# A change to a kernel

A Trainium2 kernel in Tile. Each change is traced through the code before it is run; then its result is given, and at the end why.

## The inputs

From the reference program:

~~~python
D_MODEL = 1024
BATCH = 1
SEQ = 256
DEPTH = 2
N_MIXERS = 4
EPS = 1e-6
Q_BLOCK = 128
CHUNK = 128
MLA_HEADS = 8
MLA_NOPE = 128
MLA_ROPE = 64
MLA_V = 128
MLA_Q_LORA = 384
MLA_KV_LORA = 256
ROPE_THETA = 10000.0
DIFF_HEADS = 8
DIFF_HD = D_MODEL // (2 * DIFF_HEADS)
MLSTM_HEADS = 8
MLSTM_QK = D_MODEL // 2 // MLSTM_HEADS
MLSTM_V = D_MODEL // MLSTM_HEADS
RET_HEADS = D_MODEL // 256
RET_QK = 256
RET_V = 2 * D_MODEL // RET_HEADS
FFN_HIDDEN = 2816
CONV_W = 3
DEPTH_2 = 1
HEAD_DIM = 64
MOBA_HEADS = 8
MOBA_BLOCK = 256
MOBA_TOPK = 3
DSA_HEADS = 8
DSA_MAX_TOPK = 256
IDX_HEADS = 8
IDX_DIM = 64
N_GROUPS = 4
EXPERTS_PER_GROUP = 8
N_EXPERTS = N_GROUPS * EXPERTS_PER_GROUP
EXPERT_TOPK = 2
EXPERT_FF = 512
DISPATCH_BLOCK = 256
Q_CHUNK = 128
RMS_EPS = 1e-6
NEG = -1e30
MOBA_WIDTH = MOBA_HEADS * HEAD_DIM
DSA_WIDTH = DSA_HEADS * HEAD_DIM
IDX_SCALE = (IDX_HEADS * IDX_DIM) ** -0.5
IN_COLS = sum(IN_SIZES)
SPLIT_POINTS = tuple(int(v) for v in np.cumsum(IN_SIZES)[:-1])
def setup_inputs(seed=0):
    out = dict(first_inputs(seed))
    for name, value in second_inputs(seed + 1).items():
        if name != "x":
            out[name + "_2"] = value
    return out
def setup_inputs(seed=0):
    import zlib
    import numpy as np
    out = dict(_drawn_inputs(seed))
    spreads = {}
    factors = {'ffn_conv_b': 3.262,
     'diff_subln_g': 3.859,
     'g_mix_2': 4.96,
     'g_ffn_2': 4.033,
     'b_group_2': 8.0,
     'b_expert_2': 8.0,
     'g_final_2': 2.836}
    for name, (base, spread) in spreads.items():
        noise = np.random.default_rng([zlib.crc32(name.encode()), seed]).standard_normal(out[name].shape)
        drawn = base * np.exp(spread * noise) if base else spread * noise
        out[name] = __import__('jax').numpy.asarray(drawn.astype(out[name].dtype))
    for name, factor in factors.items():
        out[name] = (out[name] * factor).astype(out[name].dtype)
    return out
~~~

## The kernel

This version passes the check below. Parts that the changes do not touch are left out, as marked.

~~~python
import itertools
import math
from contextlib import ExitStack, contextmanager
import numpy as np
import concourse.bass as bass
import concourse.tile as tile
from concourse import mybir
from concourse._compat import with_exitstack
FT = mybir.dt.float32
FR = mybir.dt.float32r
BF = mybir.dt.bfloat16
I32 = mybir.dt.int32
U32 = mybir.dt.uint32
AF = mybir.ActivationFunctionType
OP = mybir.AluOpType
AX = mybir.AxisListType
SB, KB = 4, 2
SLOTS = "eewww1ww023"
D = 1024
T = 256
# ... lines 21 to 24 left out
IDX_SCALE = 512 ** -0.5
# ... lines 26 to 47 left out
class Net:
# ... lines 49 to 65 left out
    def ps(self, shape=(512,)):
        return self.t(self.pp, (512,), FT, "ps", 8)
# ... lines 68 to 87 left out
    def wsplit(self, raw, n, *where, eng=None):
        hi, lo = self.pair(n, *where)
        v = lambda x: x
        if len(raw.shape) > 2:
            sh = raw.shape[1:]
            if len(sh) == 2:
                v = lambda x: x.rearrange("p (a b) -> p a b", a=sh[0])
            else:
                v = lambda x: x.rearrange("p (a b c) -> p a b c", a=sh[0], b=sh[1])
        self.nc.scalar.activation(v(hi), raw, AF.Copy)
        (eng or self.nc.vector).tensor_sub(v(lo), raw, v(hi).bitcast(FT))
        return hi, lo
    def mm3(self, out, a, b, start, stop):
        mm = self.nc.tensor.matmul
        mm(out, a[0], b[0], start=start, stop=False)
        mm(out, a[0], b[1], start=False, stop=False)
        mm(out, a[1], b[0], start=False, stop=stop)
    def bcast(self, pool, src, n=D, tag="gb"):
        t = self.t(pool, (n,), FT, tag, 1)
        self.nc.sync.dma_start(t, src.partition_broadcast(128))
        return t
    def newton(self, ssq, n):
        v = self.nc.vector
        x = self.small(n)
        v.tensor_scalar(x, ssq, 2.0 ** 26 / 128, EPS * 2.0 ** 26, op0=OP.mult, op1=OP.add)
        y = self.small(n)
        t = self.small(n)
        v.tensor_scalar(y.bitcast(I32), x.bitcast(I32), -0.5, float(0x5F3759DF - 2 ** 31), op0=OP.mult, op1=OP.add)
        for i in range(3):
# ... lines 117 to 121 left out
            v.scalar_tensor_tensor(y, t, -3.0 * (1, 4, 256)[i], y, op0=OP.add, op1=OP.mult)
        return y
    def rsqrt(self, ssq, n):
        v = self.nc.vector
        x, q, y, t = [self.small(n) for _ in range(4)]
        self.nc.scalar.activation(q, ssq, AF.Sqrt, scale=1.0 / 128, bias=self.eps)
        v.tensor_scalar(x, ssq, 1.0 / 128, EPS, op0=OP.mult, op1=OP.add)
# ... lines 129 to 131 left out
        v.tensor_scalar(t, t, -0.5, 1.5, op0=OP.mult, op1=OP.add)
        v.tensor_mul(y, y, t)
        return y
    def rstd_begin(self, s):
        self.nc.vector.tensor_scalar(s[:, 2:3], s[:, 0:1], EPS, None, op0=OP.add)
    def root(self, s):
        self.nc.scalar.activation(s[:, 4:5], s[:, 1:2], AF.Sqrt, bias=s[:, 2:3])
        self.nc.vector.tensor_scalar(s[:, 3:4], s[:, 1:2], s[:, 2:3], -0.5, op0=OP.add, op1=OP.mult)
    def rstd_end(self, s, rooted=False):
# ... lines 141 to 146 left out
        v.scalar_tensor_tensor(y, t, 1.5, y, op0=OP.add, op1=OP.mult)
        return y
    def square(self, p, s, i, j=None):
        j = self.t(self.dp, (512,), BF, "junk", 1) if j is None else j
        self.nc.scalar.activation(j, p, AF.Square, scale=1.0 / 32.0, accum_out=s[:, i:i + 1])
# ... lines 152 to 157 left out
    def settled(self):
        with ExitStack() as s:
            for x in self.after:
                s.enter_context(self.tc.issue_after(x))
            yield
    def evac(self, ps, hi, lo):
        a = self.nc.scalar.activation(hi, ps, AF.Copy)
        d = self.nc.vector.tensor_sub(lo, ps, hi.bitcast(FT))
        return a.ins, d.ins
    def transposed(self, y, n, hi, lo, b):
        for k0 in range(0, n, 4):
            m = min(4, n - k0)
            p = self.ps()
            for k in range(m):
                self.nc.tensor.transpose(p[:, k * 128:(k + 1) * 128], y[:, (k0 + k) * 128:(k0 + k + 1) * 128], self.ident)
            pv = p.rearrange("p (k t) -> p k t", k=4)[:, :m]
            sl = lambda x: x[:, k0:k0 + m, b * 128:(b + 1) * 128]
            x = self.evac(pv, sl(hi), sl(lo))
# ... lines 176 to 178 left out
    def gain(self, src, eng=None):
        self.gp = self.t(self.dp, (D,), FT, "gain", 1)
# ... lines 181 to 183 left out
    def gained(self, b, eng):
        w = [self.t(self.np, (512,), FT, f"nu{n}", 2) for n in range(2)]
        for n in range(2):
            if eng[n]:
                sl = slice(n * 512, (n + 1) * 512)
# ... lines 189 to 192 left out
    def diag(self, r):
        dg = self.t(self.np, (128,), FT, "dg", 2)
        self.nc.vector.tensor_scalar(dg, self.ident, r, None, op0=OP.mult)
        return dg
    def turned(self, w, dg):
        q = [self.ps().rearrange("p (k t) -> p k t", k=4) for _ in range(2)]
# ... lines 199 to 201 left out
    def spun(self, w, r):
        self.nc.vector.tensor_scalar(w[0], w[0], r, None, op0=OP.mult)
        self.nc.scalar.activation(w[1], w[1], AF.Copy, scale=r)
        q = [self.ps().rearrange("p (k t) -> p k t", k=4) for _ in range(2)]
        for k in range(8):
            self.nc.tensor.transpose(q[k // 4][:, k % 4], w[k // 4][:, k % 4 * 128:(k % 4 + 1) * 128], self.ident)
        return q
    def hi(self, q, xT, b, i):
        return self.nc.scalar.activation(xT[0][:, 4 * i:4 * i + 4, b * 128:(b + 1) * 128], q[i], AF.Copy)
    def lo(self, q, xT, b, i):
        sl = lambda x: x[:, 4 * i:4 * i + 4, b * 128:(b + 1) * 128]
        return self.nc.vector.tensor_sub(sl(xT[1]), q[i], sl(xT[0]).bitcast(FT))
    def both(self, q, xT, b):
        for i in range(2):
            a, d = self.hi(q, xT, b, i), self.lo(q, xT, b, i)
        self.after = [x.ins for x in (self.pool_ins, a, d)]
    def first(self, gnext):
        nc = self.nc
        xT = self.xt()
        with self.phase("np") as self.np, self.ordered():
            self.table(AF.Sqrt)
            s = [self.small(8) for _ in range(2)]
            w, dg = [], []
            for b in range(2):
                for i, p in enumerate(self.halves(self.h[:, b])):
# ... lines 227 to 235 left out
    def finish(self, accs, g, gnext, work, steady=True):
        nc, v, h = self.nc, self.nc.vector, self.h
        sl = [slice(0, 512), slice(512, 1024)]
# ... lines 239 to 244 left out
        with self.ordered():
            sa, sh, u = [[self.small(8) for _ in range(2)] for _ in range(2)] + [[[None, None], [None, None]]]
            def mul(b, n):
                u[b][n] = self.t(self.np, (512,), FT, f"nu{n}", 2)
                v.tensor_mul(u[b][n], accs[b][n], g[:, sl[n]])
            def add(b, r, n):
                v.scalar_tensor_tensor(h[:, b, sl[n]], u[b][n], r, h[:, b, sl[n]], op0=OP.mult, op1=OP.add)
# ... lines 252 to 258 left out
            for n in range(2):
                add(0, r3, n)
# ... lines 261 to 274 left out
            for i in range(2):
                self.hi(q0, xT, 0, i)
                early(xT, 0, i, 0)
                add(1, r2, i)
                self.square(h[:, 1, sl[i]], sh[1], i)
            w1 = self.gained(1, (nc.gpsimd, nc.gpsimd))
            for i in range(2):
                self.lo(q0, xT, 0, i)
# ... lines 283 to 290 left out
            for i in range(2):
                a = self.hi(q1, xT, 1, i)
                early(xT, 1, i, 0)
                d = self.lo(q1, xT, 1, i)
                early(xT, 1, i, 1)
            self.after = [x.ins for x in (self.pool_ins, a, d)]
        with self.settled():
# ... lines 298 to 303 left out
    def out_split(self, k, *where, eng=None):
        _, tiles, pieces, *_ = self.o
        pieces[k] = self.wsplit(tiles[k // 4][:, (k % 4) * D:(k % 4 + 1) * D], D, *where, eng=eng)
    def out_mm(self, ks, bs=(0, 1), ns=(0, 1)):
        aT, _, pieces, accs, done = self.o
        ks = list(ks)
        if not accs:
            accs.extend(self.acc() for _ in range(2))
        for b in bs:
            for n in ns:
                for k in ks:
                    a = [x[:, k, b * 128:(b + 1) * 128] for x in aT]
                    self.mm3(accs[b][n], a, [x[:, n * 512:(n + 1) * 512] for x in pieces[k]], k == 0, k == 7)
# ... lines 317 to 339 left out
    def setup(self):
# ... lines 341 to 344 left out
        keep = lambda shape, tag, dt=FT: self.t(self.cp, shape, dt, tag, 1)
# ... lines 346 to 348 left out
        self.h = self.t(self.hp, (2, D), FT, "h", 1)
# ... lines 350 to 352 left out
        c = self.t(self.cp, (C_PM,), FT, "consts", 1)
        nc.sync.dma_start(c, self.ins["consts"][:, :C_PM])
        nc.sync.dma_start(self.h[:, 1], xv[:, 1])
        self.dense, self.perm = self.t(self.dp, (C_N - C_COS,), FT, "dense", 1), self.t(self.dp, (128,), FR, "perm", 1)
        self.ranks = self.t(self.dp, (2, 128), BF, "ranks", 1)
        self.ident, self.io = c[:, C_ID:C_ID + 128], c[:, C_IO:C_IO + 128]
# ... lines 359 to 362 left out
    def pipe(n, *stages, drain=()):
        state = {}
        for t in range(n + len(stages) - 1):
            if 0 <= t - n < len(drain):
                drain[t - n]()
            for lag, stage in enumerate(stages):
                if 0 <= t - lag < n:
                    state[t - lag] = stage(t - lag, state.get(t - lag))
    def late_consts(self):
        raw = self.t(self.lp, (3, 128), FT, "raw", 1)
        for t, at, n in ((raw.rearrange("p a b -> p (a b)"), C_PM, 384), (self.dense, C_COS, C_N - C_COS)):
            self.nc.sync.dma_start(t, self.ins["consts"][:, at:at + n])
        self.nc.gpsimd.tensor_copy(self.perm, raw[:, 0])
# ... lines 376 to 388 stand in the diff
        self.nc.gpsimd.memset(z, 0.0)
        for j in range(2):
            r = slice(64 * (1 - j), 64 * (1 - j) + 64)
            for x in out[j]:
                self.nc.gpsimd.tensor_copy(x[r], z[r])
        return out
    def rope_split(self, ps, out):
        v = self.nc.vector
        u = self.A((T,), "ru")
        def put(w):
            v.tensor_add(u, u, w)
            for j, (hi, lo) in enumerate(out):
                r = slice(64 * j, 64 * j + 64) if len(out) > 1 else slice(0, 128)
                self.nc.scalar.activation(hi[r], u[r], AF.Copy)
                v.tensor_sub(lo[r], u[r], hi[r].bitcast(FT))
        return self.rope_from(ps, u, True, put)
# ... lines 405 to 411 stand in the diff
        nc.gpsimd.tensor_mul(u, u, self.cos)
        def finish():
            p2 = self.ps()[:, :T]
            for i in range(2):
                nc.tensor.matmul(p2, self.perm, q[i], start=i == 0, stop=i == 1)
            w = self.A((T,), "rw", bufs=1)
# ... lines 418 to 427 stand in the diff
    def mla_begin(self):
        nc = self.nc
        w = lambda n: self.ins[n][0]
        t = [self.t(self.wp, (4096,), FT, "w", self.NW) for _ in range(2)]
        self.lat_w, self.lat = t, {}
        for j in range(4):
            for t, name, n in zip(self.lat_w, ("mla_w_dq", "mla_w_dkv"), (384, 320)):
                nc.sync.dma_start(t[:, 2 * j * n:2 * (j + 1) * n].rearrange("p (k n) -> p k n", k=2), w(name)[j * 256:(j + 1) * 256].rearrange("(k p) n -> p k n", p=128))
        self.gl = self.bcast(self.lp, w("mla_q_norm_g"), 384, "gq"), self.bcast(self.lp, w("mla_kv_norm_g"), 256, "gk")
        tu, _ = self.wload(w("mla_w_ukv").rearrange("(k p) n -> p k n", p=128), (2, 2048))
# ... lines 438 to 440 left out
    def mla_split(self, j, *where):
        out = []
        for i, n in ((0, 768), (1, 640)):
            raw = self.lat_w[i][:, j * n:(j + 1) * n]
            hi, lo = where[i] if len(where) > i else self.pair(n)
            self.nc.scalar.activation(hi, raw, AF.Copy)
            self.nc.vector.tensor_sub(lo, raw, hi.bitcast(FT))
            out.append((hi, lo))
        self.lat[j] = out
    def mla(self, xT):
        nc, ins, A = self.nc, self.ins, self.A
# ... lines 452 to 456 left out
        with self.phase("mla") as self.ap:
# ... lines 458 to 460 left out
            accs = [self.acc() for _ in range(2)]
            def latent(b, js):
                for j in js:
                    for kk in range(2):
                        k = 2 * j + kk
                        a = [x[:, k, b * 128:(b + 1) * 128] for x in xT]
                        for i, n in ((0, 384), (1, 320)):
                            self.mm3(accs[b][i][:, :n], a, [x[:, kk * n:(kk + 1) * n] for x in self.lat[j][i]], k == 0, k == 7)
# ... lines 469 to 478 left out
            def kv_split(q, k, eng=None):
                kvp[q, k] = self.wsplit(tu[:, k * 2048 + q * 1024:k * 2048 + (q + 1) * 1024], 1024, eng=eng)
# ... lines 481 to 486 left out
            def normed(b):
                v = nc.vector
                aq, ak = accs[b]
                s, x, q, y1, t = [self.small(2) for _ in range(5)]
                y = ys[:, b]
                nc.scalar.activation(y[:, 384:640], ak[:, :256], AF.Square, accum_out=s[:, 1:2], scale=math.sqrt(384 / 256))
                nc.scalar.activation(y[:, :384], aq[:, :384], AF.Square, accum_out=s[:, 0:1])
                nc.scalar.activation(q, s, AF.Sqrt, scale=1.0 / 384.0, bias=self.eps)
                v.tensor_scalar(x, s, 1.0 / 384.0, EPS, op0=OP.mult, op1=OP.add)
# ... lines 496 to 498 left out
                v.scalar_tensor_tensor(y1, t, -3.0, y1, op0=OP.add, op1=OP.mult)
                v.scalar_tensor_tensor(y[:, 384:640], ak[:, :256], y1[:, 1:2], gk, op0=OP.mult, op1=OP.mult)
                v.scalar_tensor_tensor(y[:, :384], aq[:, :384], y1[:, 0:1], gq, op0=OP.mult, op1=OP.mult)
                for z in range(2):
                    nc.scalar.activation(y[:, 640 + 64 * z:704 + 64 * z], ak[:, 256:320], AF.Copy)
                return y
            def turned(b, y):
                self.transposed(y[:, 384:640], 2, ck[0], ck[1], b)
                nc.tensor.transpose(pkr[:, b * 128:(b + 1) * 128], y[:, 640:768], self.ident)
                return self.transposed(y, 3, cq[0], cq[1], b)
            def value(q, b):
                p = self.ps()
                for k in range(2):
                    wv = [x.rearrange("p (h c) -> p h c", h=4)[:, :, 128:] for x in kvp[q, k]]
                    self.mm3(p.rearrange("p (h c) -> p h c", h=4), [x[:, k, b * 128:(b + 1) * 128] for x in ck], wv, k == 0, k == 1)
# ... lines 514 to 520 left out
            with self.settled():
# ... lines 522 to 526 left out
            for q in range(2):
# ... lines 528 to 532 left out
                for hh in range(4):
                    p = self.ps()
                    for k in range(2):
                        self.mm3(p[:, :T], [x[:, hh * 256:hh * 256 + 128] for x in kvp[q, k]], [x[:, k, :] for x in ck], k == 0, k == 1)
                    self.evac(p[:, :T], *[x[:, 4 * q + hh] for x in kn])
                self.evac(value(q, 1), *[x[:, 1, q * 512:(q + 1) * 512] for x in v])
            scale = 192 ** -0.5
            oT = self.xt()
            cur = {}
            def project(hd, _):
                q, pr, jj = hd // 4, hd // 2 % 2, hd % 2
                tv = tq[q][:, :2304].rearrange("p (k h c) -> p k h c", k=3, h=4)
                if jj == 0:
                    with self.settled():
                        wr = self.wsplit(tv[:, :, 2 * pr:2 * pr + 2, 128:], 384, self.ap, "r", 1)
                        cur["nope"] = self.wsplit(tv[:, :, 2 * pr:2 * pr + 2, :128], 768)
                    qr = self.pair(T, self.ap, "qr", 2)
                    p = self.ps()[:, :T]
                    for k in range(3):
                        self.mm3(p, [x[:, k * 128:(k + 1) * 128] for x in wr], [x[:, k, :] for x in cq], k == 0, k == 2)
                    cur["qr"] = qr
                    rope = self.rope_split(p, [qr])
                p = self.ps()[:, :T]
                for k in range(3):
                    self.mm3(p, [x[:, k * 256 + jj * 128:k * 256 + (jj + 1) * 128] for x in cur["nope"]], [x[:, k, :] for x in cq], k == 0, k == 2)
                qn = self.pair(T, self.ap, "qn", 2)
                self.evac(p, *qn)
                if jj == 0:
                    rope()
                return qn, cur["qr"]
            def scores(hd, st):
                qn, qr = st
                sc = self.ps().rearrange("p (b k) -> p b k", b=2)
                for b in range(2):
                    bs = slice(b * 128, (b + 1) * 128)
                    self.mm3(sc[:, b], [x[:, bs] for x in qn], [x[:, hd] for x in kn], True, False)
                    self.mm3(sc[:, b], [x[:, bs] for x in qr], kr[hd % 2], False, True)
                mx = self.small(2)
                nc.vector.reduce_max(mx, sc, axis=AX.X)
                nc.vector.tensor_scalar(mx, mx, -scale, None, op0=OP.mult)
                pb = A((2, T), "P", bufs=2)
                sm = self.small(2)
                for b in range(2):
                    nc.scalar.activation(pb[:, b], sc[:, b], AF.Exp, scale=scale, bias=mx[:, b:b + 1], accum_out=sm[:, b:b + 1])
# ... lines 577 to 582 left out
            def values(hd, pT):
                po = self.ps()[:, :T]
                for kb in range(2):
                    self.mm3(po, [x[:, kb, hd * 128:(hd + 1) * 128] for x in v], [x[:, kb] for x in pT], kb == 0, kb == 1)
                self.evac(po, oT[0][:, hd], oT[1][:, hd])
            step = lambda k: lambda: self.out_step(k)
            self.out_begin(oT, w("mla_w_o"))
            self.pipe(8, project, scores, lambda hd, pb: self.att_T(pb, True), values, drain=(step(0), step(1), step(2)))
        return self.proj_out(self.to_ffn(ins["norm_g"][0, 1], ins["norm_g"][1, 0]))
    def split_tiles(self, n, tag, bufs=1):
        return [self.A((n,), tag + x, FR, bufs) for x in ("", "l")]
    def att_T(self, pr, split=False):
        pt = self.ps().rearrange("p (k q) -> p k q", k=2)
        for b in range(2):
            for kb in range(2):
                self.nc.tensor.transpose(pt[:, kb, b * 128:(b + 1) * 128], pr[b][:, kb * 128:(kb + 1) * 128], self.ident)
# ... lines 599 to 603 left out
        self.nc.scalar.activation(pT, pt, AF.Copy)
        return pT
    def bproj(self, out, w, xT, sl=slice(0, T), ks=range(8)):
        for k in ks:
            self.mm3(out[:, sl], [x[:, k * 128:(k + 1) * 128] for x in w], [x[:, k, sl] for x in xT], k == 0, k == 7)
    def aproj_part(self, p, pc, xT, b, ks):
        for k in ks:
            a = [x[:, k, b * 128:(b + 1) * 128] for x in xT]
            self.mm3(p[b], a, [x[:, (k % 2) * 512:(k % 2 + 1) * 512] for x in pc[k // 2]], k == 0, k == 7)
    def aproj_head(self, t, n=3):
        with self.settled():
            pc = [self.wsplit(t[0][:, j * 1024:(j + 1) * 1024], 1024) for j in range(n)]
        def early(xT, b, i, lo):
            self.begun = self.begun or (self.acc(), pc)
            for k in range(4 * i, min(4 * i + 4, 2 * n)):
                for j in range(2 - lo):
                    w = pc[k // 2][j][:, (k % 2) * 512:(k % 2 + 1) * 512]
                    self.nc.tensor.matmul(self.begun[0][b], xT[lo][:, k, b * 128:(b + 1) * 128], w, start=k + j + lo == 0, stop=False)
        return [t], early
    def aproj(self, tw, xT, out):
        split = lambda j: self.wsplit(tw[:, j * 1024:(j + 1) * 1024], 1024)
# ... lines 625 to 629 left out
        for j in range(len(pc), 4):
            with self.settled():
# ... lines 632 to 636 left out
    def chunk(self, tw, n, c):
        return self.wsplit(tw[:, :8 * n].rearrange("p (k n) -> p k n", k=8)[:, :, c * 128:(c + 1) * 128], 1024)
# ... lines 639 to 645 left out
    def diff(self, xT):
        nc, ins, A = self.nc, self.ins, self.A
        wq = ins["diff_w_qkv"][0].rearrange("(k p) n -> p k n", p=128)
        scale = 0.125
        with self.phase("lag") as lag:
            end = self.to_ffn(ins["norm_g"][1, 1], ins["g_mix_2"][0], lag)
            self.diff_heads(xT, wq, scale, lag)
            return self.proj_out(end, 5)
    def diff_heads(self, xT, wq, scale, lag):
        nc, ins, A = self.nc, self.ins, self.A
        with self.phase("diff") as self.ap:
# ... lines 657 to 659 left out
            with self.settled():
                nc.vector.tensor_scalar(sg, sg, 1.0 - LAM_INIT, None, op0=OP.mult)
                l2 = self.small(2)
                lq = lp.rearrange("p (a b) d -> p a b d", b=2)
                nc.vector.tensor_mul(lq[:, :, 0], lq[:, :, 0], lq[:, :, 1])
                nc.vector.reduce_sum(l2, lq[:, :, 0], axis=AX.X)
                nc.scalar.activation(l2, l2, AF.Exp)
                nc.vector.scalar_tensor_tensor(nlam, l2[:, 1:2], -LAM_INIT, l2[:, 0:1], op0=OP.add, op1=OP.subtract)
            v = A((2, D), "v")
            for n in range(2):
# ... lines 670 to 676 stand in the diff
                    cur["k"] = self.wload(wq[:, :, 1024 + q * 512:1024 + (q + 1) * 512], (8, 512))[0]
# ... lines 678 to 687 stand in the diff
                nc.scalar.activation(qq, p, AF.Copy)
                bias = A((2, T), "bias", bufs=2)
                with self.settled():
                    nc.gpsimd.tensor_scalar(bias, self.const(C_DIST, 512).rearrange("p (b k) -> p b k", b=2), -(2.0 ** -(hd + 1)) / scale, None, op0=OP.mult)
                return qq, kp, bias
# ... lines 693 to 706 stand in the diff
                    pa.append((s, sm, rc))
                self.positive = pa[1][1][:, 0:1]
                return pa
            def differ(pa):
                for s, sm, rc in pa:
                    nc.vector.reciprocal(rc, sm)
                    nc.vector.tensor_scalar(rc[:, 1:2], rc[:, 1:2], nlam, None, op0=OP.mult)
                    nc.vector.tensor_scalar(s[:, 0], s[:, 0], rc[:, 0:1], None, op0=OP.mult)
                    nc.vector.scalar_tensor_tensor(s[:, 0], s[:, 1], rc[:, 1:2], s[:, 0], op0=OP.mult, op1=OP.add)
                return [x[0][:, 0] for x in pa]
            group = {hd: (g, n) for g, n in ((0, 3), (3, 3), (6, 2)) for hd in range(g, g + n)}
            def values(hd, pT):
                g, n = group[hd]
                if hd == g:
# ... lines 721 to 723 left out
                for b in range(2):
                    for kb in range(2):
                        nc.tensor.matmul(po[:, b], pT[:, kb, b * 128:(b + 1) * 128], v[:, kb, hd * 128:(hd + 1) * 128], start=kb == 0, stop=kb == 1)
                nc.scalar.activation(o[:, :, hd - g], po, AF.Copy)
                for b in range(2):
                    j = self.t(self.dp, (512,), BF, "junk", 1)
                    i = b * n + hd - g
                    nc.scalar.activation(j[:, :128], o[:, b, hd - g], AF.Square, accum_out=s8[:, i:i + 1])
# ... lines 732 to 737 left out
            def put(p, at):
                hi, lo = [at(x) for x in oT]
                a = nc.scalar.activation(hi, p, AF.Copy, scale=sg)
                d = nc.vector.scalar_tensor_tensor(lo, p, sg, hi.bitcast(FT), op0=OP.mult, op1=OP.subtract)
                return a.ins, d.ins
            def turn(g):
# ... lines 744 to 746 left out
                for b in range(2):
                    p = self.ps()
                    for hh in range(n):
                        nc.tensor.transpose(p[:, hh * 128:(hh + 1) * 128], o[:, b, hh], self.ident)
                    self.after = put(p[:, :n * 128].rearrange("p (h t) -> p h t", h=n), lambda x: x[:, g:g + n, b * 128:(b + 1) * 128])
# ... lines 752 to 785 left out
                values(7, pT[7])
                turn(3)
                normed(6)
                mm(2)
                turn(6)
                self.out_mm((3, 4, 5, 6, 7), (0,))
    def masked_scores(self, q, kp, mask):
        nc, A = self.nc, self.A
        scale = 0.125
# ... lines 795 to 804 stand in the diff
            ss.append(s)
        nc.vector.tensor_scalar(mx, mx, -scale, None, op0=OP.mult)
        for j in range(2):
            for b in range(2):
                i = 2 * j + b
                nc.scalar.activation(ss[j][:, seg[b]], ss[j][:, seg[b]], AF.Exp, scale=scale, bias=mx[:, i:i + 1], accum_out=sm[:, i:i + 1])
        nc.vector.reciprocal(rc, sm)
        for j in range(2):
            for b in range(2):
                i = 2 * j + b
                nc.vector.tensor_scalar(ss[j][:, seg[b]], ss[j][:, seg[b]], rc[:, i:i + 1], None, op0=OP.mult)
        return ss
    def masked_T(self, ss):
        out = []
        for s in ss:
            pt = self.ps()
            for i in range(3):
                self.nc.tensor.transpose(pt[:, i * 128:(i + 1) * 128], s[:, i * 128:(i + 1) * 128], self.ident)
            pT = self.A((384,), "hpT", bufs=3)
            self.nc.scalar.activation(pT, pt[:, :384], AF.Copy)
            out.append(pT)
        return out
    def masked_values(self, pTs, v, pr, oT):
        po = self.ps()
        for j in range(2):
            cs = slice((2 * pr + j) * 64, (2 * pr + j + 1) * 64)
            r = slice(64 * j, 64 * j + 64)
# ... lines 832 to 850 left out
    def hyb_heads(self, xT, oTs):
        nc, A, load = self.nc, self.A, self.hyb_load
        wi = self.ins["w_in_2"][0].rearrange("(k p) n -> p k n", p=128)
        with self.phase("hatt") as self.ap:
            def qhead(tw, m, later=False):
                t = A((T,), "hq", bufs=6)
                p = self.ps()[:, :T]
                self.bproj(p, self.chunk(tw, 512, m), xT)
                return t, self.rope_from(p, t, later)
            def khead(tw, m, later=False):
                p = self.ps()[:, :T]
                self.bproj(p, self.chunk(tw, 512, m), xT)
# ... lines 863 to 869 stand in the diff
                vs.append(v)
            value_proj(1024)
            tw = load(3072, 512)
            def proj_idx(m):
                t, fin = qhead(tw, m, True)
                qi.append(t)
                return fin
            late = []
            for m in range(4):
                late.append(proj_idx(m))
                if m:
# ... lines 881 to 907 stand in the diff
            def index(b, sums):
                nk = 128 * (b + 1)
# ... lines 910 to 925 stand in the diff
                            nc.vector.scalar_tensor_tensor(ac, rz, wiv[:, b, hd:hd + 1], ac, op0=OP.mult, op1=OP.add)
                nc.vector.tensor_add(ac, ac, cs)
                def select(r):
                    if r < 8:
                        m8 = self.small(8)
                        nc.vector.max(m8, ac)
                        nc.vector.match_replace(ac, m8, ac, -3.0e38)
                        return
                    nc.vector.tensor_scalar(ac, ac, -1.0e38, None, op0=OP.is_lt)
                    nc.vector.tensor_scalar(ac, ac, -NEG, NEG, op0=OP.mult, op1=OP.add)
# ... lines 936 to 938 left out
            def project(i, _):
# ... lines 940 to 945 left out
                kp, f1 = khead(tws[z][0], pr, True)
# ... lines 947 to 959 left out
                return q, kp
# ... lines 961 to 976 left out
    def gates_load(self, half):
        nc, w = self.nc, lambda n: self.ins[n + "_2"][0]
        self.tg = [self.hyb_load(3656 + z * 1024 + half * 512, 512) for z in range(2)]
        tpp = self.t(self.wp, (4096,), FT, "w", self.NW)
        self.tp = [tpp[:, z * 2048:(z + 1) * 2048] for z in range(2)]
        for z, n in enumerate(("w_proj_a", "w_proj_b")):
            nc.sync.dma_start(self.tp[z].rearrange("p (k n) -> p k n", k=4), w(n)[:, half * 512:(half + 1) * 512].rearrange("(k p) n -> p k n", p=128))
    def hyb_gates(self, xT, oTs, mixT):
        nc, A = self.nc, self.A
        with self.phase("hout") as self.ap:
            for half in range(2):
                if half:
                    self.gates_load(half)
# ... lines 990 to 996 left out
                for m in range(4):
# ... lines 998 to 1003 left out
                    for z in range(2):
                        pc = self.wsplit(tp[z].rearrange("p (k n) -> p k n", k=4)[:, :, m * 128:(m + 1) * 128], 512)
                        for k in range(4):
                            self.mm3(pp[:, z], [x[:, k * 128:(k + 1) * 128] for x in pc], [x[:, k, :] for x in oTs[z]], k == 0, k == 3)
                    nc.vector.tensor_mul(sg, sg, pp)
                    nc.gpsimd.tensor_add(sg[:, 0], sg[:, 0], sg[:, 1])
                    self.evac(sg[:, 0], mixT[0][:, half * 4 + m], mixT[1][:, half * 4 + m])
    def router_load(self, pool):
        nc = self.nc
        w = lambda n: self.ins[n + "_2"][0]
        wr, br = self.router = self.t(pool, (8, 36), FT, "wr", 1), self.t(pool, (36,), FT, "br", 1)
# ... lines 1015 to 1020 left out
    def to_moe(self):
        nc, v, h = self.nc, self.nc.vector, self.h
        N = lambda shape, tag, dt=FT, bufs=1: self.t(self.np, shape, dt, tag, bufs)
# ... lines 1024 to 1028 left out
        v.tensor_scalar(rev, io[:, 0:4], -1.0, 5.0, op0=OP.mult, op1=OP.add)
        asg, one, ex = N((2, 32), "asg", BF), N((2, 2, 32), "one", BF), N((2, 32), "ex")
        cm, m8 = self.small(2), [self.small(8) for _ in range(2)]
        gm = self.gm = self.small(2, "gm", bufs=1)
        self.p1 = self.small(2, "p1", bufs=1)
        sel, sn = [self.small(8).rearrange("p (b g) -> p b g", b=2) for _ in range(2)]
        i8, f8 = N((2, 8), "i8", U32), self.small(4)
        def choose(b, lp, r):
            lg, g1, c1 = self.lg[:, b], gm[:, b:b + 1], cm[:, b:b + 1]
            yield v.scalar_tensor_tensor(lg, lp[:, b * 36:(b + 1) * 36], r, br, op0=OP.mult, op1=OP.add)
# ... lines 1039 to 1045 left out
            yield v.tensor_scalar(f8[:, 2 * b:2 * b + 2], i8[:, b, 0:2], 1.0, None, op0=OP.add)
# ... lines 1047 to 1049 left out
        def go(accs, work):
# ... lines 1051 to 1056 left out
            def turned(b, n):
                yT[b, n] = N((4, 128), "yT", bufs=3)
                p = self.ps()
                for k in range(4):
                    nc.tensor.transpose(p[:, k * 128:(k + 1) * 128], ys[b][:, (4 * n + k) * 128:(4 * n + k + 1) * 128], self.ident)
                nc.scalar.activation(yT[b, n], p.rearrange("p (k t) -> p k t", k=4), AF.Copy)
# ... lines 1063 to 1065 left out
            ss = [self.small(8) for _ in range(2)]
            def half(b, n):
                sl = slice(n * 512, (n + 1) * 512)
                yield v.tensor_add(h[:, b, sl], h[:, b, sl], accs[b][n])
                self.square(h[:, b, sl], ss[b], n)
                yield (nc.gpsimd, v)[n].tensor_mul(ys[b][:, sl], h[:, b, sl], self.gp[:, sl])
            self.accs = accs
            def kept(b):
                for n in range(2):
                    nc.tensor.matmul(accs[b][n], self.ident, h[:, b, n * 512:(n + 1) * 512], start=True, stop=False)
            def scale(b):
                yield self.rstd_begin(ss[b])
                yield rs.append(self.rstd_end(ss[b]))
            def place(b):
                yk = ys[b].rearrange("q (p k) -> q k p", k=8)
                hi, lo = self.xs[0][:, b], self.xs[1][:, b]
                nc.scalar.activation(hi, yk, AF.Copy, scale=rs[b])
                if b:
                    nc.scalar.activation(ys[b], ys[b], AF.Copy, scale=rs[b])
                else:
                    nc.gpsimd.tensor_scalar(ys[b], ys[b], rs[b], None, op0=OP.mult)
                nc.gpsimd.tensor_sub(lo, yk, hi.bitcast(FT))
            def run(*gs):
                for _ in itertools.zip_longest(*gs):
# ... lines 1090 to 1092 left out
            with self.ordered():
                run(half(0, 0))
                run(half(0, 1))
                run(scale(0))
                for n in range(2):
                    turned(0, n)
                run(half(1, 0))
# ... lines 1100 to 1108 left out
                run(half(1, 1))
                for _ in range(5):
                    next(c0)
                run(scale(1), c0)
# ... lines 1113 to 1124 left out
                v.scalar_tensor_tensor(self.rank, rp[:, 0:64].rearrange("p (b e) -> p b e", b=2), 1.0, asg, op0=OP.add, op1=OP.mult)
# ... lines 1126 to 1129 left out
    def gates(self, tmp):
# ... lines 1131 to 1137 left out
        v.tensor_scalar(dn, p1, 1.0, None, op0=OP.add)
# ... lines 1139 to 1145 left out
    def spill(self, key):
# ... lines 1147 to 1154 left out
        v.scalar_tensor_tensor(it[:, 0], it[:, 1], -32.0, m8, op0=OP.mult, op1=OP.add)
        v.tensor_scalar(it[:, 1], it[:, 1], 128.0, 64.0, op0=OP.mult, op1=OP.add)
# ... lines 1157 to 1159 left out
        v.tensor_scalar(f8, it[:, 0], -1.0, 0.0, op0=OP.add, op1=OP.max)
        v.tensor_copy(self.ei, f8)
    def wtile(self):
        where = SLOTS[self.wi % len(SLOTS)]
        self.wi += 1
        pool, tag, bufs = {"e": (self.mw0, "mw", 2), "w": (self.wp, "w", self.NW)}.get(where) or (self.mwa[int(where)], "mw", 1)
        return self.t(pool, (4096,), FT, tag, bufs)
    def wslot(self, name, p, x):
# ... lines 1168 to 1175 left out
        elif p < 15:
# ... lines 1177 to 1188 left out
    def turn(self, hid, hT, pt):
        for c in range(4):
            self.nc.tensor.transpose(pt[:, c * 128:(c + 1) * 128], hid[:, c], self.ident)
        self.nc.scalar.activation(hT.rearrange("p c s -> p (c s)"), pt, AF.Copy)
        return hT
    def weights(self):
        self.fetch(2 - len(self.ahead))
        return [self.ahead.pop(0) for _ in range(2)]
    def fetch(self, n):
        for _ in range(n):
# ... lines 1199 to 1209 left out
    def pairs(self, ps):
        nc, v, io, accs = self.nc, self.nc.vector, self.io, self.accs
        mm = nc.tensor.matmul
        A = lambda shape, tag, dt=FT, bufs=1: self.t(self.ep, shape, dt, tag, bufs)
# ... lines 1214 to 1268 left out
        before = None
# ... lines 1270 to 1304 left out
    def overflow(self):
        nc, tc = self.nc, self.tc
        n = nc.values_load(self.ni[0:1, 0:1], min_val=0, max_val=7)
        A = lambda shape, tag, dt=FT, bufs=1: self.t(self.ep, shape, dt, tag, bufs)
        own = A((2, 4, 64), "oh", FR), A((2, 4, 64), "og"), A((8, 256), "xg"), A((4, 128), "hid"), A((4, 128), "hT")
        wt, ps = [self.wtile() for _ in range(3)], [self.ps() for _ in range(4)]
# ... lines 1311 to 1375 left out
    def final(self, accs):
# ... lines 1377 to 1379 left out
        def half(b, n):
            self.square(accs[b][n], s[b], n, self.junk)
            if n == 0:
                v.tensor_mul(y[:, b, n], accs[b][n], self.gp[:, :512])
        def put(b, r):
# ... lines 1385 to 1412 left out
    def ffn(self, i, xT, gnext):
        nc, ins, A = self.nc, self.ins, self.A
        wd = ins["ffn_w_down"][i].rearrange("(m p) n -> p m n", p=128)
        accs = [self.acc() for _ in range(2)]
        with self.phase("ffn") as self.ap, self.phase("ffnn") as self.np:
# ... lines 1418 to 1438 left out
            for m0 in range(0, 22, 4):
                ng = min(4, 22 - m0)
                (tg, _), (tv, _) = self.up_load(i, m0)
                td, _ = self.wload(wd[:, m0:m0 + ng, :], (ng, D))
# ... lines 1443 to 1528 left out
~~~

## The check

Each version is built for the chip and then run in the instruction-level simulator with its race detector on. The run must end, and the outputs must be finite and agree with the reference within bounds. A version can fail by a data race, a semaphore race, a deadlock, NaN or inf, wrong values, a read of memory that it has not written, or a refusal by the build. The simulator fills memory that was never written with NaN and refuses most reads of bytes that still belong to an earlier tile. Tile gives a tile its slot at its first write; tiles of one tag take their slots in the order in which the code first writes them, while other ready work may be reordered; a deadlock over slots is found when the kernel is built.

## Change 1, to the kernel above

~~~diff
--- before.py
+++ after.py
@@ -376,13 +376,6 @@
         self.nc.gpsimd.tensor_copy(self.ranks, raw[:, 1:3])
     def A(self, shape, tag, dt=FT, bufs=1):
         return self.t(self.ap, shape, dt, tag, bufs)
-    def padded(self, tag, bufs):
-        out = [self.A((T,), f"{tag}{j}", bufs=bufs) for j in range(2)]
-        with self.settled():
-            for j in range(2):
-                r = slice(64 * (1 - j), 64 * (1 - j) + 64)
-                self.nc.gpsimd.memset(out[j][r], 0.0)
-        return out
     def zeroed(self, tag):
         z = self.A((T,), "rw")
         out = [self.pair(T, self.ap, f"{tag}{j}", 1) for j in range(2)]
@@ -405,7 +398,7 @@
     def rope_from(self, ps, out, later=False, put=None):
         nc = self.nc
         q = self.pair(T, self.ap, "rq", 2)
-        u = self.A((T,), "ru") if isinstance(out, list) else out
+        u = out
         nc.scalar.activation(q[0], ps, AF.Copy)
         nc.scalar.activation(u, ps, AF.Copy)
         nc.gpsimd.tensor_sub(q[1], u, q[0].bitcast(FT))
@@ -418,10 +411,6 @@
             nc.vector.tensor_mul(w, p2, self.sin)
             if put:
                 put(w)
-            elif isinstance(out, list):
-                for j in range(2):
-                    r = slice(64 * j, 64 * j + 64)
-                    nc.gpsimd.tensor_add(out[j][r], u[r], w[r])
             else:
                 nc.gpsimd.tensor_add(out, u, w)
         return finish if later else finish()
@@ -670,7 +659,6 @@
                 tw, _ = self.wload(wq[:, :, 2048 + n * 512:2048 + (n + 1) * 512], (8, 512))
                 self.aproj(tw, xT, lambda b: v[:, b, n * 512:(n + 1) * 512])
             oT, cur = [], {}
-            kps = [self.padded(f"kp{i}", 1) for i in range(KB)]
             def project(hd, _):
                 q, hh = hd // 4, hd % 4
                 if hh == 0:
@@ -678,10 +666,8 @@
                     cur["q"] = self.wload(wq[:, :, q * 512:(q + 1) * 512], (8, 512))[0]
                 p = self.ps()[:, :T]
                 self.bproj(p, self.chunk(cur["k"], 512, hh), xT)
-                kp = kps[hd % KB]
-                for j in range(2):
-                    r = slice(64 * j, 64 * j + 64)
-                    nc.scalar.activation(kp[j][r], p[r], AF.Copy)
+                kp = A((T,), "kp", bufs=KB)
+                nc.scalar.activation(kp, p, AF.Copy)
                 p = self.ps()[:, :T]
                 self.bproj(p, self.chunk(cur["q"], 512, hh), xT)
                 qq = A((T,), "dq", bufs=KB)
@@ -693,14 +679,17 @@
             def weigh(hd, st):
                 qq, kp, bias = st
                 pa = []
+                sc2 = [self.ps().rearrange("p (b k) -> p b k", b=2) for _ in range(2)]
                 for b in range(2):
-                    sc = self.ps().rearrange("p (j k) -> p j k", j=2)
                     for j in range(2):
-                        nc.tensor.matmul(sc[:, j], qq[:, b * 128:(b + 1) * 128], kp[j], start=True, stop=True)
+                        r = slice(64 * j, 64 * j + 64)
+                        nc.tensor.matmul(sc2[j][:, b], qq[r, b * 128:(b + 1) * 128], kp[r], start=True, stop=True)
+                for b in range(2):
+                    sc = [x[:, b] for x in sc2]
                     s = A((2, T), "s", bufs=SB)
                     mx, sm, rc = self.small(2), self.small(2), self.small(2)
                     for j in range(2):
-                        nc.vector.tensor_tensor_reduce(out=s[:, j], in0=sc[:, j], in1=bias[:, b], scale=1.0, scalar=-3e38, op0=OP.add, op1=OP.max, accum_out=mx[:, j:j + 1])
+                        nc.vector.tensor_tensor_reduce(out=s[:, j], in0=sc[j], in1=bias[:, b], scale=1.0, scalar=-3e38, op0=OP.add, op1=OP.max, accum_out=mx[:, j:j + 1])
                     nc.vector.tensor_scalar(mx, mx, -scale, None, op0=OP.mult)
                     for j in range(2):
                         nc.scalar.activation(s[:, j], s[:, j], AF.Exp, scale=scale, bias=mx[:, j:j + 1], accum_out=sm[:, j:j + 1])
@@ -795,10 +784,13 @@
         seg = (slice(0, 128), slice(128, 384))
         mx, sm, rc = self.small(4), self.small(4), self.small(4)
         ss = []
+        half = lambda x, j: x[64 * j:64 * j + 64]
+        scs = [self.ps() for _ in range(2)]
+        for b in range(2):
+            for j in range(2):
+                nc.tensor.matmul(scs[j][:, seg[b]], half(q, j)[:, b * 128:(b + 1) * 128], half(kp, j)[:, :128 * (b + 1)], start=True, stop=True)
         for j in range(2):
-            sc = self.ps()
-            nc.tensor.matmul(sc[:, 0:128], q[:, 0:128], kp[j][:, 0:128], start=True, stop=True)
-            nc.tensor.matmul(sc[:, 128:384], q[:, 128:256], kp[j], start=True, stop=True)
+            sc = scs[j]
             s = A((384,), "hs", bufs=4)
             for b in range(2):
                 nc.vector.tensor_tensor_reduce(out=s[:, seg[b]], in0=sc[:, seg[b]], in1=mask[:, seg[b]], scale=1.0, scalar=-3e38, op0=OP.add, op1=OP.max, accum_out=mx[:, 2 * j + b:2 * j + b + 1])
@@ -863,7 +855,7 @@
                 kp = kps[m]
                 return kp, self.rope_from(p, kp, later)
             vs, tws, qi = [], [], []
-            kps = [self.padded(f"hk{i}", 1) for i in range(4)]
+            kps = [A((T,), f"hk{i}") for i in range(4)]
             def value_proj(c):
                 v = A((2, 512), "hv", bufs=2)
                 self.aproj(load(c, 512), xT, lambda b: v[:, b])
@@ -881,27 +873,26 @@
                     late.pop(0)()
             tw = self.wload(wi[:, :, 3584:3656], (8, 72))[1]
             hi, lo = self.pair(1024)
-            for z in range(2):
-                o = lambda x: x.rearrange("p (k n) -> p k n", k=8)[:, :, 64 * z:64 * z + 64]
-                nc.scalar.activation(o(hi), tw[:, :, 0:64], AF.Copy)
-                nc.vector.tensor_sub(o(lo), tw[:, :, 0:64], o(hi).bitcast(FT))
-            wh, wl = self.wsplit(tw[:, :, 64:72], 64)
+            cols = lambda x: x.rearrange("p (k n) -> p k n", k=8)
+            for a, b, c, d in ((0, 72, 0, 72), (72, 128, 8, 64)):
+                nc.scalar.activation(cols(hi)[:, :, a:b], tw[:, :, c:d], AF.Copy)
+                nc.vector.tensor_sub(cols(lo)[:, :, a:b], tw[:, :, c:d], cols(hi)[:, :, a:b].bitcast(FT))
             p = self.ps()[:, :T]
             self.bproj(p, (hi, lo), xT)
-            ki = self.padded("ki", 1)
-            rope = self.rope_from(p, ki, True)
+            wiT = A((T,), "iacc", bufs=2)
+            nc.scalar.activation(wiT[64:72], p[64:72], AF.Copy, scale=IDX_SCALE)
+            ki = A((T,), "ki")
+            kraw = A((T,), "iacc", bufs=2)
+            for z in range(2):
+                nc.scalar.activation(kraw[64 * z:64 * z + 64], p[0:64], AF.Copy)
+            rope = self.rope_from(kraw, ki, True)
             late.pop()()
-            p = self.ps()
-            for k in range(8):
-                self.mm3(p[:8, :T], [x[:, k * 8:(k + 1) * 8] for x in (wh, wl)], [x[:, k, :] for x in xT], k == 0, k == 7)
-            wiT = A((T,), "iacc", bufs=2)
-            nc.scalar.activation(wiT[:8], p[:8, :T], AF.Copy, scale=IDX_SCALE)
             rope()
             wiv = A((2, 8), "wiv")
             def index_weights():
                 p = self.ps()
                 for b in range(2):
-                    nc.tensor.transpose(p[:, b * 8:b * 8 + 8], wiT[:8, b * 128:(b + 1) * 128], self.ident[:8, :8])
+                    nc.tensor.transpose(p[:, b * 8:b * 8 + 8], wiT[64:72, b * 128:(b + 1) * 128], self.ident[64:72, 64:72])
                 nc.scalar.activation(wiv.rearrange("p b h -> p (b h)"), p[:, :16], AF.Copy)
             mask = A((384,), "dmask")
             cau = self.const(C_CAU, 384)
@@ -910,16 +901,19 @@
                 ms = mask[:, 0:128] if b == 0 else mask[:, 128:384]
                 cs = cau[:, 0:128] if b == 0 else cau[:, 128:384]
                 ac = A((T,), "iacc", bufs=2)[:, :nk]
-                for h0 in range(0, 8, 512 // nk):
-                    p = self.ps().rearrange("p (h k) -> p h k", k=nk)
-                    for z in range(512 // nk):
+                m = 512 // nk
+                for h0 in range(0, 8, 2 * m):
+                    rows = [slice(64 * j, 64 * j + 64) for j in range(2)]
+                    pj = [self.ps().rearrange("p (h k) -> p h k", k=nk) for _ in range(2)]
+                    for z in range(m):
+                        for j, r in enumerate(rows):
+                            nc.tensor.matmul(pj[j][:, z], qi[h0 // 2 + z][r, b * 128:(b + 1) * 128], ki[r, :nk], start=True, stop=True)
+                    rls = [A((512,), "irelu", bufs=2) for _ in range(2)]
+                    for rl, p in zip(rls, pj):
+                        nc.scalar.activation(rl, p.rearrange("p h k -> p (h k)"), AF.Relu)
+                    for z in range(2 * m):
                         hd = h0 + z
-                        nc.tensor.matmul(p[:, z], qi[hd // 2][:, b * 128:(b + 1) * 128], ki[hd % 2][:, :nk], start=True, stop=True)
-                    rl = A((512,), "irelu", bufs=2)
-                    nc.scalar.activation(rl, p.rearrange("p h k -> p (h k)"), AF.Relu)
-                    for z in range(512 // nk):
-                        hd = h0 + z
-                        rz = rl[:, z * nk:(z + 1) * nk]
+                        rz = rls[z % 2][:, z // 2 * nk:(z // 2 + 1) * nk]
                         if hd == 0:
                             nc.vector.tensor_scalar(ac, rz, wiv[:, b, hd:hd + 1], None, op0=OP.mult)
                         else:
~~~

### Trace

1. The hunks, in order.
 - `padded` goes.
 - `rope_from` loses its list branch and the `ru` tile on that path; `u = out`.
 - diff heads: the padded pair `kps` becomes one `kp` tile, tag "kp", bufs KB=2, copied whole from `p`.
 - `weigh`: two "ps" tiles `sc2[j]`, with matmuls on rows 64j..64j+63 into `sc2[j][:, b]`.
 - `masked_scores`: the same with `scs[j]` and `half`.
 - `kps` of the hybrid heads: four plain [128,256] tiles `hk0..3`.
 - index projection: one packed 128-column weight pair, `wiT` on partitions 64..71, `kraw` (tag "iacc"), `ki` plain.
 - `index`: two PSUM tiles and two "irelu" tiles per trip, heads split by parity.

2. Removed name `padded`: its printed callers were `kp{i}`, `hk{i}` and `ki`, and all three are replaced. List arguments to `rope_from`: `rope_split` passes `u`, a tile, together with `put`. `khead` passes `kps[m]`, now a tile; `qhead` passes `t`; the index key passes `ki`, now a tile. The `elif` therefore has no printed user. Lines 940 to 945 and 947 to 959 are left out and cannot be checked.

3. The zero padding: what did it do? Before, `kp[0]` held rows 0..63 and zeros in rows 64..127, so a K=128 product gave head j only. Now the product contracts only rows r=64j..64j+63 of `qq` and `kp`. The zero terms vanish and the sum is the same. `activation(kp, p)` writes all 128 partitions before `kp[r]` is read. Both operands start at the same partition, 0 or 64, which the Trainium skill's tensor engine page allows as row tiles.

4. Two row tiles of TensorE run concurrently; can they hit one bank? The PSUM page warns that different row tiles writing one bank and quadrant collide, and the Tile page says that Tile gives only queue order between two TensorE instructions. In `weigh`, (b=0,j=0) goes to `sc2[0][:,0]`, (b=0,j=1) to `sc2[1][:,0]`, (1,0) to `sc2[0][:,1]`, (1,1) to `sc2[1][:,1]`. Row tile 0 always goes to tile 0 and row tile 64 to tile 1. `ps()` is a full 512 x 4 = 2048 byte bank, so the banks differ. In `masked_scores`, `scs[j]` follows j. In `index`, `pj[j]` follows j. No bank receives both row tiles; reuse of a bank passes through the readers of the old tile, since its slot must be released.

5. Written bits: each of these matmuls has `start=True, stop=True`. The second one in a bank clears the bits of the first, but nothing accumulates on the first, and its data stays. `scs[j]` receives columns 0:128 and 128:384. The reads are `sc[:, seg[b]]`, all written. `masked_T` reads 384 columns of `s`, both segments written.

6. Shapes in `masked_scores`: b=0 has q columns 0:128 and k columns 0:128, output 128 wide. b=1 has q columns 128:256 and k columns :256, output 256 wide = 384-128. They match.

7. PSUM slots: `weigh` now holds two "ps" tiles where it held one in program order. Can this close a cycle among 8? Both are written before the first reduce, and both are released by reduces of the same call. Four accumulation banks, if open at the tail, plus these two plus one for `po` is 7. The unprinted schedule of lines 752 to 785 cannot be fully counted. The `s` tiles remain four, two per call, first written after the scores and released by att_T of an earlier head. `masked_scores` and `index` likewise take two at once.

8. Rotation of `kp`: in `pipe`-like lag, project(t) writes kp(t) while kp(t-1) waits for weigh(t-1). Head 0 takes one slot, head 1 the other, head 2 the slot of head 0, whose weigh is already issued; head 7 follows head 5. `dq` has the same bufs and lifetime, and so did the old rotation `hd % KB`. Closed.

9. Packed weights: `hi` has 1024 = 8 x 128 columns. Trip 1: columns 0:72 from `tw` 0:72. Trip 2: columns 72:128 (56) from 8:64 (56). All 128 columns of each k are written in hi and lo. `bproj` slices k*128..(k+1)*128. Output rows: 0..63 key, 64..71 index weights, 72..127 a spare copy of key columns 8..63, finite and never read.

10. `wiT[64:72]` from `p[64:72]`: both start at 64, 8 partitions. Then `transpose(p[:, b*8:b*8+8], wiT[64:72, ...], ident[64:72, 64:72])`. The identity's diagonal block is an 8x8 identity; both operands start at partition 64 and K=8. The output is [128,8] at columns 0:8 and 8:16, and 16 are read. Both transposes use the same row tile into that bank. The unwritten rows of `wiT` are never read. The scale IDX_SCALE is retained.

11. `kraw`: z=0 writes partitions 0..63 and z=1 writes 64..127, both from `p[0:64]`. Is a ScalarE copy from partition 0 to start 64 legal? Input and output each carry their own start address, both starts are quadrant boundaries and 64 channels fit. The Trainium skill does not forbid ScalarE such a move, and states its two-input restriction only for VectorE SBUF inputs. The result is the doubled key that the duplicated weight columns gave before, so `perm`, `cos` and `sin` see the same contents. `rope_from` then reads `kraw` twice on ScalarE. GpSimd reads `u` and `q[0]`, both in SBUF, never PSUM.

12. Slots of "iacc", bufs=2: first writes are `wiT`, `kraw`, then `ac` of b=0, then `ac` of b=1. Could `ac` wait for ever? `kraw` is released after the two copies of `rope_from`. `wiT` is released after the transposes of `index_weights`, which must precede any `index` use of `wiv` anyway. The call itself stands in left-out lines. `ac` b=0 is first written by the multiply that reads `wiv` and also `rz`, which comes from products with `ki`, so both releases are upstream of it. No cycle.

13. `index` by hand. b=0: nk=128, m=4, h0=0 only. z=0..3 uses qi[0..3]; j=0,1 gives head 2z+j in `pj[j][:, z]`. Four columns of 128 fill 512. Accumulation takes z=0..7: `rls[z%2]`, columns (z//2)*128. Head 5 is rls[1], block 2, thus qi[2] row half 1: right. b=1: nk=256, m=2, h0=0 and 4. h0=4 uses qi[2], qi[3]; z=3 gives head 7 from rls[1], block 1: right. `hd == 0` starts `ac` once, in the same head order as before.

14. "irelu": two tiles per trip in two slots. The second trip's Relu waits for the eight or four vector reads of the first, all earlier in program order. Closed. The new local `m` and the loop names a, b, c, d in `hyb_heads` meet no printed closure that needs an outer value; `value_proj(c)` and `index(b, ...)` have parameters of their own.

15. Space: `padded` pairs shrink to single tiles (kp 4 to 2, hk 8 to 4, ki 2 to 1), each 1 KiB. No tag grows.

16. Weighing: no fault follows from the printed lines. The riskiest new access is the concurrent 64-row matmuls; `sc2[j]`, `scs[j]` and `pj[j]` keep each row tile in its own bank. Next come the copy from partitions 0..63 to 64..127 and the live PSUM count in unseen lines. The forecast is a pass.

Verdict before the run: it passes the check (chance of passing: 86 in 100).

### Result

The version passed the check. It also gave the right result on a Trainium2 chip.

## Why change 1 passed

A near version read memory that it had not written, or went out of bounds:

~~~text
RuntimeError: Attempt to read data for sbuf tensor ru_93_433 (id: 84) accessed memory that's potentially conflicting with
  - ru_96_436 (line 65, id: 87)
~~~

From that version to this one:

~~~diff
--- before.py
+++ after.py
@@ -399,5 +399,5 @@
         nc = self.nc
         q = self.pair(T, self.ap, "rq", 2)
-        u = self.A((T,), "ru") if put else out
+        u = out
         nc.scalar.activation(q[0], ps, AF.Copy)
         nc.scalar.activation(u, ps, AF.Copy)
~~~

The easiest break is the identity of `u` on the `put` path. `rope_split` creates `u = self.A((T,), "ru")`, and its `put` closes over that tile: `v.tensor_add(u, u, w)`. It hands the same tile to `rope_from(ps, u, True, put)`. With `u = out`, the copy `nc.scalar.activation(u, ps, AF.Copy)` and the multiplication by `self.cos` write the very tile that `put(w)` later reads. The old conditional also chose `out` here, since a tile is not a list, so both forms give the same tile to every printed caller.

The near version differs only in `self.A((T,), "ru") if put else out`. There `rope_from` fills a second "ru" tile, while `put` reads the first one, which nothing has written. The default is `bufs=1`, so both share one slot. The message names exactly such a pair: a read of `ru_93_433` conflicts with `ru_96_436`. The rule, most reads of bytes that belong to another tile are refused, comes from the check and the message.

For the new 64-row products, the Trainium skill's PSUM page forbids different row tiles in one bank at once. `sc2[j]`, `scs[j]` and `pj[j]` give each row half its own full-bank tile. The chip run gave the right result too.

The trace in hindsight. The forecast was right. Steps 3, 4, 9, 10 and 13 decide it: row halves contract the right data, banks stay apart per row tile, and the packed index weights and head order map correctly. Step 2 notes that `rope_split` passes `u` with `put`, but does not check that `put` reads the tile that `rope_from` writes, which is the near version's fault. Step 7 rests on left-out lines for the live PSUM count, step 2 for callers not printed, and step 12 for the call of `index_weights`. The result settles those doubts, and the chip result settles the copy from partitions 0..63 to 64..127 in step 11.

To carry over. When a helper's choice between its output argument and a scratch tile is rewritten, check that every callback closing over the caller's tile reads the same tile the helper writes. When zero padding gives way to 64-row products, check that each row tile keeps its own PSUM bank.
